# Attention, feed-forward, bidirectional delta-rule recurrence and mixture-of-experts block

A Trainium2 kernel in raw Bass, and a series of changes to it. Each change is traced through the code, then its result is given.

The kernel keeps its activations in one SBUF tensor, `arena`, and accumulates in the eight PSUM banks of `ps`. SP streams weights through a ring of six slots counted by `slot_full`, PE multiplies, ACT and DVE empty the banks, and Pool applies the rotary step and clears padding. After attention and a feed-forward block, a loop of `NQ` = 4 turns, 256 features each, runs the recurrence in two directions and two steps; an output projection, a router and a loop over pairs of experts follow. PE, ACT and DVE each run their own copy of the loop. Counting semaphores order them: `stage[name].ps` and `stage[name].sb` within a step, `in_par` and `head_done` between turns.

## The inputs

The reference program's inputs, by name, type and shape:

~~~text
x: float32 [1, 256, 1024]
positions: int32 [1, 256]
ln_mix: float32 [2, 1024]
ln_ffn: float32 [2, 1024]
a_wqkv: float32 [1, 1024, 9216]
a_qk_norm: float32 [1, 2, 3, 128]
a_wo: float32 [1, 1024, 1024]
b_mu: float32 [1, 8, 1024]
b_wrkv: float32 [1, 3, 1024, 1024]
b_w0: float32 [1, 2, 1024]
b_w1: float32 [1, 2, 1024, 64]
b_w2: float32 [1, 2, 64, 1024]
b_a0: float32 [1, 2, 1024]
b_a1: float32 [1, 2, 1024, 64]
b_a2: float32 [1, 2, 64, 1024]
b_g1: float32 [1, 1024, 128]
b_g2: float32 [1, 128, 1024]
b_kk: float32 [1, 1024]
b_ka: float32 [1, 1024]
b_rk: float32 [1, 1024]
b_lnx: float32 [1, 2, 1024]
b_wo: float32 [1, 1024, 1024]
c_wa: float32 [0, 1024, 544]
c_qa_norm: float32 [0, 384]
c_kva_norm: float32 [0, 128]
c_wq_b: float32 [0, 384, 1536]
c_wkv_b: float32 [0, 128, 2048]
c_qk_norm: float32 [0, 2, 96]
c_wo: float32 [0, 1024, 1024]
f_w13: float32 [1, 1024, 5632]
f_w2: float32 [1, 2816, 1024]
m_router: float32 [1, 1024, 8]
m_w13: float32 [1, 8, 1024, 7168]
m_w2: float32 [1, 8, 3584, 1024]
~~~

## The kernel

This version passes the check below. Parts that the changes do not touch are left out, as marked.

~~~python
import math
from contextlib import ExitStack, contextmanager
import numpy as np
import concourse.bass as bass
from concourse import mybir
F32 = mybir.dt.float32
I32 = mybir.dt.int32
ALU = mybir.AluOpType
ACT = mybir.ActivationFunctionType
AX = mybir.AxisListType.X
P = 128
D = 1024
S = 256
T = S // P
KB = D // P
EPS = 1e-6
NEG = -1e30
GROUPS = 3
HEAD = 128
ROT = 32
HG = 2
FF = 2816
FFE = 3584
EXPERTS = 8
RH = 64
RQ = 256
NQ = D // RQ
RHD = D // RH
LORA = 64
GN_EPS = 64e-5
DECAY = math.exp(-0.5)
BLK = 16
SLOT = 4096
R = 6
U_QKV = 18
U_AWO = 2
U_FF = 17
U_RKV = 6
U_BWO = 2
U_DENSE = U_QKV + U_AWO + U_FF + U_RKV + U_BWO
U_EXPERT = 21
C_ID = 0
C_FREQ = C_ID + P
C_TRI = C_FREQ + 16
C_TIE = C_TRI + 8 * P
C_HALF = C_TIE + 64
C_CEN = C_HALF + 2
C_ALL = C_CEN + 4 * P
# ... lines 49 to 76 left out
    def __init__(self, eng, sem):
        self.eng, self.sem, self.n, self.off = eng, sem, 0, 0
    def link(self, ins):
        self.n += 1
        ins.then_inc(self.sem, 1)
        self.eng.wait_ge(self.sem, self.off + self.n)
    @contextmanager
    def repeated(self, i, times, each):
        start, self.off = self.n, i * each
        yield
        assert self.n - start == each, f"links in a turn: {self.n - start}"
        self.n, self.off = start + each * times, 0
def ff_plan(groups, first):
    order, u = [], first
    pairs = -(-groups // 2)
    for p in range(pairs):
        for g in range(2 * p, min(2 * p + 2, groups)):
            order.append(("up", g, u)); u += 1
        if p:
            order.append(("down", p - 1, u)); u += 1
    order.append(("down", pairs - 1, u))
    return order
def build(nc, x_in, pos_in, const_in, mask_in, vec_in, rows_in, qk_rows, qk_cols, wqkv, awo, wrkv, w0, w1, w2, a0, a1, a2,
          g1, g2, bwo, fw13, fw2, router, mw13, mw2, out):
    ctx = ExitStack()
    with ctx:
        arena = ctx.enter_context(nc.sbuf_tensor("arena", [P, 53200], F32))
        ps = ctx.enter_context(nc.psum_tensor("ps", [P, 8, 512], F32))
        def sem(name):
            return ctx.enter_context(nc.semaphore(name))
        class Region:
            def __init__(self, at, end):
                self.at, self.end = at, end
            def take(self, *shape, parts=P):
                n = math.prod(shape)
                v = arena[0:parts, self.at:self.at + n]
                self.at += n
                assert self.at <= self.end, (self.at, self.end)
                if len(shape) > 1:
                    names = "abcd"[:len(shape)]
                    v = v.rearrange(f"p ({' '.join(names)}) -> p {' '.join(names)}",
                                    **{n: s for n, s in zip(names, shape)})
                return v
# ... lines 120 to 130 left out
        def tri(n):
            return const[:, C_TRI + n * P:C_TRI + (n + 1) * P]
# ... lines 133 to 150 left out
        sg = m.take(2, S)
        rw = m.take(KB, EXPERTS)
        logits = m.take(T, EXPERTS)
        comb = m.take(T, EXPERTS)
# ... lines 155 to 171 left out
        rows = m.take(5, RQ)
        mixo = m.take(T, D)
        kkn = m.take(T, RQ)
        y_sum = m.take(T, RQ)
        small = m.take(64)
        lent = Region(3 * SLOT, R * SLOT)
        def stream(m, lent):
# ... lines 179 to 212 left out
        sc_ps, masked, maxed, prob_rdy, pT_ps, pT_sb, o_ps, o_sb = (sem(n) for n in ("sc_ps", "masked", "maxed", "prob_rdy", "pT_ps", "pT_sb", "o_ps", "o_sb"))
        oT_ps, oT_sb = sem("oT_ps"), sem("oT_sb")
        wo_ps, x_done = sem("wo_ps"), sem("x_done")
        gu_ps, sg_sb, hid_sb, dn_ps, dn_taken = (sem(n) for n in ("gu_ps", "sg_sb", "hid_sb", "dn_ps", "dn_taken"))
        lg_ps, lg_sb, lg_ex, comb_ok = (sem(n) for n in ("lg_ps", "lg_sb", "lg_ex", "comb_ok"))
        in_lora, in_par, d_ready, mix_ready, mix_ps, mix_sb, ones_ok = (sem(n) for n in ("in_lora", "in_par", "d_ready", "mix_ready", "mix_ps", "mix_sb", "ones_ok"))
        rkv_ps, rkv_sb = sem("rkv_ps"), sem("rkv_sb")
        head_done = sem("head_done")
        kk_sq, kk_ss, kk_rt, kk_ok = (sem(n) for n in ("kk_sq", "kk_ss", "kk_rt", "kk_ok"))
        gate_ps, gn_ss, gn_rt = (sem(n) for n in ("gate_ps", "gn_ss", "gn_rt"))
        class Pair:
            def __init__(self, name):
                self.ps, self.sb = sem(name + "_ps"), sem(name + "_sb")
        def turn(c, d, each=1):
            return c * (2 * each) + (d - 1) * each
        STAGES = ["za", "cum", "end", "tA", "tB", "X", "gm", "D2", "D2T", "D4", "D4T", "G2", "D8", "G3", "G4",
                  "E", "ET", "E2", "E2T", "E4T", "z0", "z1", "z2", "z3", "u", "y", "st"]
        stage = {n: Pair(n) for n in STAGES}
        ops_ok = [sem(f"ops_ok{d}") for d in range(2)]
        ke_ok = [sem(f"ke_ok{d}") for d in range(2)]
        g1_ok = [sem(f"g1_ok{d}") for d in range(2)]
        ex_ok = [sem(f"ex_ok{d}") for d in range(2)]
        kd_ok = [sem(f"kd_ok{d}") for d in range(2)]
        in_router = sem("in_router")
        vq_ok, pad_ok = sem("vq_ok"), sem("pad_ok")
        block = ctx.enter_context(nc.Block())
        free = {}
        for u in range(U_QKV):
            free[u] = (proj_ready, 2 * u + 2)
        u0 = U_QKV
        for n in range(U_AWO):
            free[u0 + n] = (wo_ps, 2 * n + 2)
        u0 += U_AWO
        FF0 = u0
        plan0 = ff_plan(FF // 256, FF0)
        for kind, n, u in plan0:
            free[u] = (gu_ps, 2 * n + 2) if kind == "up" else (dn_ps, n + 1)
        u0 += U_FF
        RKV0 = u0
        for n in range(U_RKV):
            free[u0 + n] = (rkv_ps, 2 * n + 2)
        u0 += U_RKV
        BWO0 = u0
        for n in range(U_BWO):
# ... lines 257 to 259 left out
        GUE, DNE = 2 * (FFE // 256), FFE // 512
        def arrived(eng, u, rounds=0):
            eng.wait_ge(slot_full[u % R], rounds * 32 + (u // R + 1) * 32)
        def unit(u):
            return ring[u % R]
        free_e = {}
        for e in range(2):
            for kind, n, u in ff_plan(FFE // 256, MOE0 + e * U_EXPERT):
                free_e[u] = (gu_ps, GU0 + e * GUE + 2 * n + 2) if kind == "up" else (dn_ps, DN0 + e * DNE + n + 1)
        def wait_free_e(sp, u, i):
            w = u - R
            if w < MOE0 and isinstance(i, int):
                s, n = free[w]
                sp.wait_ge(s, n)
                return
            back = 0
            if w < MOE0:
                w, back = w + 2 * U_EXPERT, 1
            s, n = free_e[w]
            per = 2 * GUE if s is gu_ps else 2 * DNE
            sp.wait_ge(s, i * per + (n - back * per))
        @block.sync
        def _(sp):
            def halves(u, dst, src):
                for a, b in zip(dst, src):
                    sp.dma_start(a, b).then_inc(slot_full[u % R], 16)
            def square(u, w):
                s = unit(u).rearrange("p (k n) -> p k n", n=512)
                w = w.rearrange("(k p) n -> p k n", p=P)
                halves(u, (s[:, 0:4], s[:, 4:8]), (w[:, 0:4], w[:, 4:8]))
            def ff_unit(kind, u, w13, wd, ff, rows=512):
                if kind == "up":
                    s = unit(u).rearrange("p (k n) -> p k n", n=512)
                    halves(u, (s[:, :, 0:256], s[:, :, 256:512]), w13)
                else:
                    n = rows // P
                    s = unit(u)[:, 0:n * D].rearrange("p (k n) -> p k n", n=D)
                    halves(u, (s[:, 0:n // 2], s[:, n // 2:n]), (wd[:, 0:n // 2], wd[:, n // 2:n]))
            def wait_free(u):
                if u >= R:
                    s, n = free[u - R]
                    sp.wait_ge(s, n)
            sp.dma_start(x, x_in.rearrange("(t p) n -> p t n", p=P)).then_inc(in_x, 16)
            sp.dma_start(const, const_in).then_inc(in_const, 16)
            sp.dma_start(amask.rearrange("p t n -> p (t n)"), mask_in).then_inc(in_small, 16)
            sp.dma_start(vec, vec_in).then_inc(in_small, 16)
            sp.dma_start(qkc, qk_cols).then_inc(in_small, 16)
            sp.dma_start(qkr, qk_rows.partition_broadcast(P)).then_inc(in_small, 16)
            sp.dma_start(pos_i, pos_in).then_inc(in_small, 16)
            for u in range(U_QKV):
                hg, g, kind = u // 9, u % 9 // 3, u % 3
# ... lines 311 to 317 left out
            for kind, n, u in plan0:
# ... lines 319 to 323 left out
                else:
                    ff_unit(kind, u, None, fw2[r0:r1, :].rearrange("(k p) n -> p k n", p=P), FF, r1 - r0)
            sp.wait_ge(x_done, 4)
            for j, w in enumerate((w1[0], w1[1], a1[0], a1[1])):
                sp.dma_start(lw1[:, j], w.rearrange("(k p) n -> p k n", p=P)).then_inc(in_lora, 16)
            sp.dma_start(lg1, g1.rearrange("(k p) n -> p k n", p=P)).then_inc(in_lora, 16)
            for n in range(U_RKV):
                wait_free(RKV0 + n)
                square(RKV0 + n, wrkv[n // 2, :, (n % 2) * 512:(n % 2 + 1) * 512])
            def rest_unit(u):
                if u < MOE0:
                    square(u, bwo[:, (u - BWO0) * 512:(u - BWO0 + 1) * 512])
                else:
                    expert_unit(plan_e[u - MOE0], 0)
            plan_e = []
            for e in range(2):
                plan_e += [(e, *a) for a in ff_plan(FFE // 256, MOE0 + e * U_EXPERT)]
            def expert_unit(item, i):
                e, kind, n, u = item
                w13 = mw13[bass.ds(i * 2 + e, 1)].rearrange("e (k p) n -> p (e k) n", p=P)
                wd = mw2[bass.ds(i * 2 + e, 1)].rearrange("e (k p) n -> p (e k) n", p=P)
                c = n * 256
                if kind == "up":
                    ff_unit(kind, u, (w13[:, :, c:c + 256], w13[:, :, FFE + c:FFE + c + 256]), None, FFE)
                else:
                    ff_unit(kind, u, None, wd[:, 4 * n:4 * n + 4, :], FFE)
            for q in range(NQ):
                if q == 0:
                    sp.wait_ge(rkv_sb, 12)
                else:
                    sp.wait_ge(head_done, q)
                c = q * RQ
                for j, (w, b) in enumerate(((w2[0], w0[0]), (w2[1], w0[1]), (a2[0], a0[0]), (a2[1], a0[1]))):
                    sp.dma_start(par_l[0:LORA, j], w[:, c:c + RQ]).then_inc(in_par, 16)
                    sp.dma_start(par_l[LORA:LORA + 1, j], b[c:c + RQ].unsqueeze(0)).then_inc(in_par, 16)
                sp.dma_start(par_g, g2[:, c:c + RQ]).then_inc(in_par, 16)
                sp.dma_start(rows, rows_in[:, c:c + RQ].partition_broadcast(P)).then_inc(in_par, 16)
            for u in range(BWO0, BWO0 + R):
                if u % R >= 3:
                    sp.wait_ge(head_done, NQ)
                wait_free(u)
                rest_unit(u)
            first = BWO0 + R - MOE0
            for item in plan_e[first:]:
                wait_free_e(sp, item[3], 0)
                expert_unit(item, 0)
            with sp.Fori(1, EXPERTS // 2) as i:
                for item in plan_e:
                    wait_free_e(sp, item[3], i)
                    expert_unit(item, i)
            sp.wait_ge(dn_taken, 4 * EXPERTS + 4)
            sp.dma_start(out.rearrange("(t p) n -> p t n", p=P), x).then_inc(out_done, 16)
            sp.wait_ge(out_done, 16)
        @block.tensor
        def _(pe):
            mm = pe.matmul
            def run(o, pairs, **kw):
                for n, (a, b) in enumerate(pairs):
                    last = mm(o, a, b, start=(n == 0), stop=(n == len(pairs) - 1))
                return last
            def rms_transposes(n, src):
                pe.wait_ge(rms_xn, n * T + T)
                for b in range(4):
                    for f in range(2):
                        for t in range(T):
                            c = (2 * b + f) * P
                            last = pe.transpose(ps[:, b, f * S + t * P:f * S + (t + 1) * P], src[:, t, c:c + P], ident)
                    last.then_inc(rms_tp, 1)
            def back_transposes(src, bank0, done, wait):
                pe.wait_ge(*wait)
                for b in range(4):
                    for f in range(2):
                        for t in range(T):
                            c = (2 * b + f) * P
                            last = pe.transpose(ps[:, bank0 + b, f * S + t * P:f * S + (t + 1) * P], src[:, t, c:c + P], ident)
                    last.then_inc(done, 1)
            def out_projection(n0, u0, srcT, ready):
                pe.wait_ge(*ready)
                for n in range(2):
                    arrived(pe, u0 + n)
                    w = unit(u0 + n).rearrange("p (k n) -> p k n", n=512)
                    for t in range(T):
                        run(ps[:, 2 * n + t, :], [(srcT[:, k, t * P:(t + 1) * P], w[:, k, :]) for k in range(KB)]).then_inc(wo_ps, 1)
# ... lines 407 to 438 left out
            for hg in range(HG):
# ... lines 440 to 463 left out
                def scores(j):
                    h, t, c = j // 2, j % 2, hg * 8 + j
                    if c >= 2:
                        pe.wait_ge(masked, c - 1)
                    q = slice(t * P, (t + 1) * P)
                    run(ps[:, 4 + c % 2, 0:S], [(qT[:, 0, h, q], kT[:, 0, h, :])])
                    run(ps[:, 4 + c % 2, S:S + P], [(qT[:, 1, h, q], kT[:, 1, h, q])])
                    run(ps[:, 4 + c % 2, S + P:512], [(qT[:, 2, h, q], kT[:, 2, h, q])]).then_inc(sc_ps, 1)
                scores(0)
                for j in range(8):
# ... lines 474 to 486 left out
                    run(ps[:, 7, 0:HEAD], [(pT[:, c % 2, 0], v[:, 0, 0, hc]), (pT[:, c % 2, 1], v[:, 1, 0, hc]),
                                           (pT[:, c % 2, 2], v[:, t, 1, hc]), (pT[:, c % 2, 3], v[:, t, 2, hc])]).then_inc(o_ps, 1)
            back_transposes(attn, 0, oT_ps, (o_sb, 16))
            out_projection(0, U_QKV, oT, (oT_sb, 4))
            rms_transposes(1, attn)
            pe.wait_ge(rms_h, 16)
            ff_units(plan0, hT, 0, 0, 0, 0, 0, (rms_h, 16), FF % 512)
            rms_transposes(2, mx.rearrange("p a k s -> p a (k s)")[:, :, 0:D])
            pe.wait_ge(in_lora, 80)
            for j in range(8):
                pe.wait_ge(mix_ready, (j + 1) * KB)
                if j < 5:
                    m_rows = LORA if j < 4 else P
                    w = lw1[:, j] if j < 4 else lg1
                    if j >= 2:
                        pe.wait_ge(mix_sb, j - 1)
                    run(ps[0:m_rows, j % 2, 0:S], [(w[:, k, :], mx[:, j % 2, k, :]) for k in range(KB)]).then_inc(mix_ps, 1)
                else:
                    for n in range(2):
                        u = RKV0 + 2 * (j - 5) + n
                        arrived(pe, u)
                        w = unit(u).rearrange("p (k n) -> p k n", n=512)
                        for t in range(T):
                            c = 4 * (j - 5) + 2 * n + t
                            if c >= 2:
                                pe.wait_ge(rkv_sb, c - 1)
                            run(ps[:, 2 + c % 2, :], [(mx[:, j % 2, k, t * P:(t + 1) * P], w[:, k, :]) for k in range(KB)]).then_inc(rkv_ps, 1)
            pe.wait_ge(mix_sb, 5)
            pe.wait_ge(rkv_sb, 12)
            with pe.Fori(0, NQ) as q:
                pe.wait_ge(in_par, q * 160 + 160)
                for d in range(2):
                    b = 4 * d
                    pe.wait_ge(head_done, q)
                    for n in range(2):
                        for t in range(T):
                            last = run(ps[:, b + n, t * RQ:(t + 1) * RQ], [(loraT[2 * n + d][:, t * P:(t + 1) * P], par_l[:, 2 * n + d, :])])
                    last.then_inc(stage["za"].ps, 1)
                for d in range(2):
                    b = 4 * d
                    o = st[d]
                    pe.wait_ge(stage["za"].sb, turn(q + 1, d, 2))
                    cen = [const[:, C_CEN + (2 * d + n) * P:C_CEN + (2 * d + n + 1) * P] for n in range(2)]
                    for t in range(T):
                        for n in range(2):
                            last = run(ps[:, b + 2 + t, n * RQ:(n + 1) * RQ], [(cen[n], o["sig"][:, t, :])])
                    last.then_inc(stage["cum"].ps, 1)
                    run(ps[:, b, 0:RQ], [(tri(LS if d == 0 else US), o["sig"][:, d, :])])
                    for pr in range(2):
                        last = run(ps[:, b, RQ + pr:RQ + pr + 1], [(o["sig"][:, 1 - d, pr * P:(pr + 1) * P], const[:, C_HALF + d:C_HALF + d + 1])])
                    last.then_inc(stage["end"].ps, 1)
                for s in range(2):
                    k = q * 2 + (s + 1)
                    def need(d, name):
                        pe.wait_ge(stage[name].sb, turn(k, d))
                    def four(d, name, bank, of, by, width=P):
                        for h in range(4):
                            last = run(ps[:, 4 * d + bank, h * width:(h + 1) * width], [(of[:, h, :], by(h))])
                        last.then_inc(stage[name].ps, 1)
                    def tile(d):
                        return s if d == 0 else 1 - s
# ... lines 548 to 563 left out
                        o, b = st[d], 4 * d
                        need(d, "tA")
                        pe.wait_ge(stage["tB"].sb, turn(k, d, 2))
                        for h in range(4):
                            last = run(ps[:, b + 2, h * P:(h + 1) * P], [(o["AR"][:, h // 2, 0, :], o["BK"][:, h, 0, :])])
                        last.then_inc(stage["X"].ps, 1)
                    for h in range(4):
                        for d in range(2):
                            o, b = st[d], 4 * d
                            bank = b + (3, 0, 1, 3)[h]
                            if h == 0 and s:
                                pe.wait_ge(stage["y"].sb, turn(k - 1, d))
                            if h == 3:
                                pe.wait_ge(stage["gm"].sb, q * 16 + (8 * s + d + 1))
                            ar = o["AR"][:, h // 2].rearrange("p a b -> p (a b)")
                            run(ps[:, bank, 0:2 * P], [(o["BK"][:, h, 0, :], ar)])
                            run(ps[:, bank, 2 * P:4 * P], [(o["BK"][:, h, 1, :], ar)]).then_inc(stage["gm"].ps, 1)
                    for d in range(2):
                        o = st[d]
                        pe.wait_ge(stage["X"].sb, turn(k, d, 2))
                        pe.wait_ge(stage["gm"].sb, q * 16 + (8 * s + d + 7))
                        four(d, "D2", 0, o["DT"], lambda h: o["D"][:, h, :])
                        four(d, "D2T", 1, o["D"], lambda h: o["DT"][:, h, :])
                    for d in range(2):
                        o = st[d]
                        need(d, "D2"); need(d, "D2T")
                        pe.wait_ge(g1_ok[d], k)
                        four(d, "D4", 2, o["D2T"], lambda h: o["D2"][:, h, :])
                        four(d, "D4T", 3, o["D2"], lambda h: o["D2T"][:, h, :])
                        four(d, "G2", 0, o["D2"], lambda h: o["G"][:, h, :])
                    for d in range(2):
                        o = st[d]
                        need(d, "D4"); need(d, "D4T")
                        four(d, "D8", 1, o["DT"], lambda h: o["D"][:, h, :])
                        need(d, "G2")
                        four(d, "G3", 2, o["D"], lambda h: o["G"][:, h, :])
                    for d in range(2):
                        o = st[d]
                        need(d, "D8"); need(d, "G3")
                        four(d, "G4", 3, o["D2"], lambda h: o["G"][:, h, :])
                    for d in range(2):
                        o = st[d]
                        need(d, "G4")
                        four(d, "E", 0, o["G"], lambda h: o["Mo"][:, h, :])
                        four(d, "ET", 1, o["Mo"], lambda h: o["G"][:, h, :])
                    for d in range(2):
                        o = st[d]
                        need(d, "E"); need(d, "ET")
                        four(d, "E2", 2, o["D"], lambda h: o["D2T"][:, h, :])
                        four(d, "E2T", 3, o["D2T"], lambda h: o["D"][:, h, :])
# ... lines 614 to 617 left out
                    def value(t, h):
                        return kkn[:, t, h * RH:(h + 1) * RH]
# ... lines 620 to 637 left out
                        o, t = st[d], tile(d)
                        need(d, "u")
                        for h in range(4):
                            u = o["z"][1][:, h * RH:(h + 1) * RH]
                            pairs = [(o["gm"][:, h, 3, :], value(t, h)), (o["gm"][:, h, 1, :], u)]
                            if s:
                                pairs.append((o["AR"][:, h // 2, 1, :], o["S0"][:, h, :]))
                            last = run(ps[:, 4 * d + 3, h * RH:(h + 1) * RH], pairs)
                        last.then_inc(stage["y"].ps, 1)
                        if not s:
                            pe.wait_ge(ke_ok[d], q * 2 + 2)
                            for h in range(4):
                                pr, r = h // 2, slice(h % 2 * RH, h % 2 * RH + RH)
                                c = slice(h * RH, (h + 1) * RH)
                                last = run(ps[r, 4 * d, pr * RH:(pr + 1) * RH],
                                           [(o["ke"][:, c], value(t, h)), (o["be"][:, c], o["z"][1][:, c])])
                            last.then_inc(stage["st"].ps, 1)
                for t in range(T):
                    last = run(ps[:, 1, t * RQ:(t + 1) * RQ], [(sgT[:, t * P:(t + 1) * P], par_g)])
                last.then_inc(gate_ps, 1)
            back_transposes(mixo, 0, oT_ps, (head_done, NQ))
            out_projection(1, BWO0, moT, (oT_sb, 8))
            rms_transposes(3, mixo)
            pe.wait_ge(rms_h, 32)
            pe.wait_ge(in_router, 16)
            for t in range(T):
                last = run(ps[:, 4, t * EXPERTS:(t + 1) * EXPERTS], [(hT[:, k, t * P:(t + 1) * P], rw[:, k, :]) for k in range(KB)])
            last.then_inc(lg_ps, 1)
            with pe.Fori(0, EXPERTS // 2) as i:
                for e in range(2):
                    ff_units(ff_plan(FFE // 256, MOE0 + e * U_EXPERT), hT, GU0 + e * GUE, 0, i * 7, i * 2 * GUE, 0,
                             (dn_taken, i * 8 + (4 * e + 4)), 512)
        @block.scalar
        def _(act):
            steps = Steps(act, act_step)
            def rms_squares(n, junk):
                for t in range(T):
                    if t:
                        act.wait_ge(rms_ss, n * T + t)
                    act.activation(junk, x[:, t, :], ACT.Square, accum_out=stat[:, 4 * n + t:4 * n + t + 1]).then_inc(rms_ss, 1)
                act.wait_ge(rms_ms, n + 1)
                act.activation(stat[:, 4 * n + 2:4 * n + 4], stat[:, 4 * n:4 * n + 2], ACT.Sqrt).then_inc(rms_rt, 1)
            def ff_gates(groups, gu0, off):
                for c in range(gu0, gu0 + 2 * groups):
                    act.wait_ge(gu_ps, off + (c + 1))
                    if not (isinstance(off, int) and c < 2):
                        act.wait_ge(hid_sb, off + (c - 1))
                    act.activation(sg[:, c % 2, :], ps[:, c % 4, 0:S], ACT.Silu).then_inc(sg_sb, 1)
# ... lines 686 to 692 left out
                def move(j):
                    kind, g, t = j // 2 % 3, j // 6, j % 2
                    if kind < 2:
                        c = hg * 12 + g * 4 + j % 6
                        act.wait_ge(qkT_ps, c + 1)
                        act.activation((qT, kT)[kind][:, g, :, t * P:(t + 1) * P],
                                       ps[:, 2 + c % 2, :].rearrange("p (h n) -> p h n", h=4), ACT.Copy,
                                       scale=qkc[:, kind * 3 + g:kind * 3 + g + 1]).then_inc(qkT_sb, 1)
# ... lines 701 to 721 left out
            for b in range(4):
                act.wait_ge(oT_ps, b + 1)
                for f in range(2):
                    last = act.activation(oT[:, 2 * b + f, :].rearrange("p (l q r) -> p r q l", q=4, r=4),
# ... lines 726 to 741 left out
            act.wait_ge(pad_ok, 4)
            with act.Fori(0, NQ) as q:
                act.wait_ge(kk_ss, q + 1)
                act.activation(small[:, 8:16], small[:, 0:8], ACT.Sqrt).then_inc(kk_rt, 1)
                for d in range(2):
                    o, b = st[d], 4 * d
# ... lines 748 to 761 left out
                    def out_of(d, name, bank, dst, width=512):
                        act.wait_ge(stage[name].ps, turn(k, d))
                        act.activation(dst, ps[:, 4 * d + bank, 0:width], ACT.Copy).then_inc(stage[name].sb, 1)
# ... lines 765 to 779 left out
                act.wait_ge(gn_ss, q + 1)
                act.activation(small[:, 32:40], small[:, 24:32], ACT.Sqrt).then_inc(gn_rt, 1)
            for b in range(4):
                act.wait_ge(oT_ps, 5 + b)
                act.activation(moT[:, 2 * b:2 * b + 2, :].rearrange("p a s -> p (a s)"), ps[:, b, :], ACT.Copy).then_inc(oT_sb, 1)
            act.wait_ge(x_done, 8)
# ... lines 786 to 792 left out
        def _(dve):
            steps = Steps(dve, dve_step)
            link = steps.link
            def attend(hg, j, c):
                h, t = j // 2, j % 2
                b = 32 + 2 * (c % 2)
                dve.wait_ge(prob_rdy, c + 1)
                link(dve.reciprocal(stat[:, b + 1:b + 2], stat[:, b + 1:b + 2]))
                dve.wait_ge(o_ps, c + 1)
                col = hg * 512 + h * HEAD
                dve.tensor_scalar(attn[:, t, col:col + HEAD], ps[:, 7, 0:HEAD], stat[:, b + 1:b + 2], None, ALU.mult).then_inc(o_sb, 1)
# ... lines 804 to 819 left out
            def ff_products(groups, gu0, off, hid_of):
                for c in range(gu0, gu0 + 2 * groups):
                    dve.wait_ge(sg_sb, off + (c + 1))
                    n = c - gu0
                    w = hid_of + n // 4 - 1
                    if n % 4 == 0 and not (isinstance(off, int) and w < 1):
                        dve.wait_ge(dn_ps, off_dn(off, w))
                    dve.tensor_tensor(hid[:, n // 4 % 2, n % 4, :], sg[:, c % 2, :], ps[:, c % 4, S:2 * S], ALU.mult).then_inc(hid_sb, 1)
            def off_dn(off, w):
                return w if isinstance(off, int) else off[1] + w
# ... lines 830 to 848 left out
            PI = 3.1415925
# ... lines 850 to 889 left out
            def add_to_x(n0):
                for n in range(4):
                    h, t = n // 2, n % 2
                    dve.wait_ge(wo_ps, n0 + n + 1)
                    dve.tensor_tensor(x[:, t, h * 512:(h + 1) * 512], x[:, t, h * 512:(h + 1) * 512], ps[:, n, :], ALU.add).then_inc(x_done, 1)
# ... lines 895 to 908 left out
            dve.tensor_tensor(d_b[:, :, 0:S - 1], hR[:, :, 1:S], hR[:, :, 0:S - 1], ALU.subtract).then_inc(d_ready, 1)
            dve.tensor_scalar(d_b[:, :, S - 1:S], hR[:, :, S - 1:S], -1.0, None, ALU.mult).then_inc(d_ready, 1)
            dve.wait_ge(d_ready, 4)
            dve.tensor_tensor(d_c, d_f, d_b, ALU.add).then_inc(d_ready, 1)
            dve.wait_ge(d_ready, 5)
            dve.tensor_scalar(d_c, d_c, 0.5, None, ALU.mult).then_inc(d_ready, 1)
            for j in range(4):
                dve.memset(loraT[j][LORA:LORA + 1, :], 1.0).then_inc(ones_ok, 1)
            dve.wait_ge(d_ready, 6)
            for j, (mu, src) in enumerate(((4, d_f), (5, d_b), (6, d_f), (7, d_b), (3, d_c), (0, d_c), (1, d_c), (2, d_c))):
                if j == 2 or j == 3 or j == 4 or j == 5 or j == 6:
                    dve.wait_ge(mix_ps, j - 1)
                elif j == 7:
                    dve.wait_ge(rkv_ps, 4)
                for k in range(KB):
                    dve.scalar_tensor_tensor(mx[:, j % 2, k, :], src[:, k, :], vec[:, 32 + mu * KB + k:33 + mu * KB + k], hR[:, k, :],
                                             ALU.mult, ALU.add).then_inc(mix_ready, 1)
            dve.wait_ge(rkv_sb, 12)
            dve.wait_ge(rkv_ps, 12)
            dve.wait_ge(pad_ok, 4)
            with dve.Fori(0, NQ) as q:
                with steps.repeated(q, NQ, LINKS):
                    qs = bass.ds(q * RQ, RQ)
                    dve.wait_ge(in_par, q * 160 + 160)
                    row = [rows[:, n, :].unsqueeze(1).broadcast_to([P, T, RQ]) for n in range(5)]
                    r_, k_, v_ = (rkv[:, n, :, qs] for n in range(3))
                    def heads(a):
                        return a.rearrange("p t (h n) -> p t h n", n=RH)
                    def per_head(n):
                        return small[:, n:n + 8].rearrange("p (t h) -> p t h", t=T)
                    def spread(n):
                        return per_head(n).unsqueeze(3).broadcast_to([P, T, 4, RH])
                    link(dve.tensor_tensor(kkn, k_, row[0], ALU.mult))
                    link(dve.tensor_tensor(w_, kkn, kkn, ALU.mult))
                    dve.tensor_reduce(per_head(0), heads(w_), AX, ALU.add).then_inc(kk_ss, 1)
                    dve.wait_ge(kk_rt, q + 1)
                    link(dve.tensor_scalar(small[:, 8:16], small[:, 8:16], 1e-12, None, ALU.max))
                    link(dve.reciprocal(small[:, 8:16], small[:, 8:16]))
                    link(dve.tensor_tensor(heads(kkn), heads(kkn), spread(8), ALU.mult))
                    for d in range(2):
                        o = st[d]
# ... lines 950 to 965 left out
                    for s in range(2):
                        k = q * 2 + (s + 1)
                        def bank(d, n, width=512):
                            return ps[:, 4 * d + n, 0:width]
                        def ready(d, name):
                            dve.wait_ge(stage[name].ps, turn(k, d))
                        def four(a):
                            return a.rearrange("p (h n) -> p h n", h=4)
                        def over(mask):
                            return tri(mask).unsqueeze(1).broadcast_to([P, 4, P])
                        for d in range(2):
                            o = st[d]
                            ready(d, "X")
                            dve.tensor_tensor(o["D"], four(bank(d, 2)), over((L16, U16)[d]), ALU.mult).then_inc(stage["X"].sb, 1)
                            dve.tensor_tensor(o["Mo"], four(bank(d, 2)), over((LOFF, UOFF)[d]), ALU.mult).then_inc(stage["X"].sb, 1)
                        for h in range(4):
                            for d in range(2):
                                o = st[d]
                                b = ps[:, 4 * d + (3, 0, 1, 3)[h], :].rearrange("p (a n) -> p a n", a=4)
                                dve.wait_ge(stage["gm"].ps, q * 16 + (8 * s + 2 * h + d + 1))
                                incl = tri((UI, LI)[d])
                                strict = tri((US, LS)[d])
                                dve.tensor_tensor(o["DT"][:, h, :], b[:, 0], tri((U16, L16)[d]), ALU.mult)
                                dve.tensor_tensor(o["gm"][:, h, 2, :], b[:, 2], strict, ALU.mult)
                                dve.tensor_tensor(o["gm"][:, h, 1::2, :], b[:, 1::2], incl.unsqueeze(1).broadcast_to([P, 2, P]), ALU.mult).then_inc(stage["gm"].sb, 1)
                        for d in range(2):
                            o = st[d]
                            dve.wait_ge(stage["gm"].sb, q * 16 + (8 * s + d + 7))
                            dve.tensor_tensor(o["G"], o["DT"], ident.unsqueeze(1).broadcast_to([P, 4, P]), ALU.add).then_inc(g1_ok[d], 1)
                        before = g1_ok
                        for name, b in (("G2", 0), ("G3", 2), ("G4", 3)):
                            for d in range(2):
                                o = st[d]
                                ready(d, name)
                                if before is g1_ok:
                                    dve.wait_ge(g1_ok[d], k)
                                else:
                                    dve.wait_ge(stage[before].sb, turn(k, d))
                                dve.tensor_tensor(o["G"], four(bank(d, b)), o["G"], ALU.add).then_inc(stage[name].sb, 1)
                            before = name
                        for name, b, src, dst, before in (("z2", 3, 1, 2, "z1"), ("z3", 1, 2, 0, "z2"), ("u", 2, 0, 1, "z3")):
                            for d in range(2):
                                o = st[d]
                                ready(d, name)
                                dve.wait_ge(stage[before].sb, turn(k, d))
                                dve.tensor_tensor(o["z"][dst], bank(d, b, RQ), o["z"][src], ALU.add).then_inc(stage[name].sb, 1)
                        for d in range(2):
                            o = st[d]
                            t = s if d == 0 else 1 - s
                            ready(d, "y")
# ... lines 1016 to 1027 left out
                    link(dve.tensor_reduce(per_head(16), heads(y), AX, ALU.add))
                    link(dve.tensor_scalar(small[:, 16:24], small[:, 16:24], 1.0 / RH, None, ALU.mult))
                    link(dve.tensor_tensor(heads(y), heads(y), spread(16), ALU.subtract))
                    link(dve.tensor_tensor(w_, y, y, ALU.mult))
                    link(dve.tensor_reduce(per_head(24), heads(w_), AX, ALU.add))
                    dve.tensor_scalar(small[:, 24:32], small[:, 24:32], 1.0 / RH, GN_EPS, ALU.mult, ALU.add).then_inc(gn_ss, 1)
                    link(dve.tensor_tensor(b_, st[0]["kd"], st[1]["kd"], ALU.add))
                    link(dve.tensor_tensor(b_, b_, r_, ALU.mult))
# ... lines 1036 to 1038 left out
                    dve.wait_ge(gn_rt, q + 1)
                    link(dve.reciprocal(small[:, 32:40], small[:, 32:40]))
                    link(dve.tensor_tensor(heads(y), heads(y), spread(32), ALU.mult))
                    link(dve.tensor_tensor(y, y, row[3], ALU.mult))
                    link(dve.tensor_tensor(y, y, row[4], ALU.add))
                    link(dve.tensor_tensor(y, y, b_, ALU.add))
                    dve.wait_ge(gate_ps, q + 1)
                    dve.tensor_tensor(mixo[:, :, qs], y, ps[:, 1, :].rearrange("p (t n) -> p t n", t=T), ALU.mult).then_inc(head_done, 1)
            add_to_x(4)
            dve.wait_ge(x_done, 8)
            rms_rest(3, mixo, 3, hT)
            dve.wait_ge(lg_ps, 1)
            link(dve.tensor_copy(logits, ps[:, 4, 0:2 * EXPERTS].rearrange("p (t e) -> p t e", t=T)))
# ... lines 1052 to 1085 left out
        def _(pool):
            pool.wait_ge(tables, 5)
            pool.wait_ge(in_small, 80)
            n_step = 0
            def link(ins):
                nonlocal n_step
                n_step += 1
                ins.then_inc(pool_step, 1)
                pool.wait_ge(pool_step, n_step)
            for hg in range(HG):
                for j in range(18):
                    c, kind, g, t = hg * 18 + j, j // 2 % 3, j // 6, j % 2
                    if kind == 2:
                        continue
                    n = hg * 12 + g * 4 + j % 6
                    pool.wait_ge(proj_taken, c + 1)
                    q = qn[:, n % 2, :, 0:ROT]
                    a, b1, b2 = rope_tmp[:, 0], rope_tmp[:, 1], rope_tmp[:, 2]
                    def along(r):
                        return r.unsqueeze(1).broadcast_to([P, 4, r.shape[-1]])
                    link(pool.tensor_tensor(a, q, along(qkr[:, kind * 3 + g, :]), ALU.mult))
                    pool.tensor_tensor(b1, a, along(cs[:, 0, t, :]), ALU.mult)
                    pool.tensor_tensor(b2[:, :, 0:16], a[:, :, 16:32], along(cs[:, 1, t, 0:16]), ALU.mult)
                    link(pool.tensor_tensor(b2[:, :, 16:32], a[:, :, 0:16], along(cs[:, 1, t, 16:32]), ALU.mult))
                    pool.tensor_tensor(q, b1, b2, ALU.add).then_inc(rope_ready, 1)
            pool.wait_ge(rkv_ps, 12)
            for d in range(2):
                pool.memset(st[d]["BK"], 0.0).then_inc(pad_ok, 1)
                pool.memset(st[d]["S0"], 0.0).then_inc(pad_ok, 1)
            pool.wait_ge(head_done, NQ)
            pool.dma_start(rw, router.rearrange("(k p) n -> p k n", p=P)).then_inc(in_router, 16)
LINKS = 26
def kernel(**inputs):
    import concourse.bacc as bacc
    from concourse.bass_utils import run_bass_kernel_spmd
    a = {n: np.asarray(v) for n, v in inputs.items()}
    def by_feature(v):
        return v.reshape(-1, KB, P).transpose(2, 0, 1).reshape(P, -1)
    qk = a["a_qk_norm"][0]
    given = {
        "x": a["x"][0],
        "pos": a["positions"][0].reshape(16, 4, 4).transpose(2, 1, 0).reshape(T, P).T,
        "const": constants()[0],
        "mask": constants()[1],
        "vec": by_feature(np.concatenate([a["ln_mix"], a["ln_ffn"], a["b_mu"][0]])),
        "rows": np.concatenate([a["b_kk"], a["b_ka"], a["b_rk"], a["b_lnx"][0]]),
        "qk_rows": qk[:, :, :ROT].reshape(6, ROT),
        "qk_cols": qk.reshape(6, HEAD).T,
        "wqkv": a["a_wqkv"][0], "awo": a["a_wo"][0], "wrkv": a["b_wrkv"][0], "w0": a["b_w0"][0], "w1": a["b_w1"][0],
        "w2": a["b_w2"][0], "a0": a["b_a0"][0], "a1": a["b_a1"][0], "a2": a["b_a2"][0], "g1": a["b_g1"][0],
        "g2": a["b_g2"][0], "bwo": a["b_wo"][0], "fw13": a["f_w13"][0], "fw2": a["f_w2"][0],
        "router": a["m_router"][0], "mw13": a["m_w13"][0], "mw2": a["m_w2"][0],
    }
    given = {n: np.ascontiguousarray(v) for n, v in given.items()}
    nc = bacc.Bacc("TRN2", target_bir_lowering=False, num_devices=1)
    args = [nc.dram_tensor(n, v.shape, mybir.dt.from_np(v.dtype), kind="ExternalInput").ap() for n, v in given.items()]
    out = nc.dram_tensor("out", (S, D), F32, kind="ExternalOutput").ap()
    build(nc, *args, out)
    r = run_bass_kernel_spmd(nc, [given], core_ids=[0])
    return r.results[0]["out"].reshape(1, S, D)
~~~

## The check

Each version is built for the chip and then run in the instruction-level simulator with its race detector on. The run must end, and the outputs must be finite and agree with the reference within bounds. A version can fail by a data race (a PSUM bank conflict among them), a semaphore race, a deadlock, NaN or inf, wrong values, a read of memory that it has not written, or a refusal by the build. The simulator fills memory that was never written with NaN and refuses most reads of bytes that still belong to an earlier tile.

## Change 1, to the kernel above

~~~diff
--- before.py
+++ after.py
@@ -230,10 +230,10 @@
         stage = {n: Pair(n) for n in STAGES}
         ops_ok = [sem(f"ops_ok{d}") for d in range(2)]
         ke_ok = [sem(f"ke_ok{d}") for d in range(2)]
+        dt_ok = [sem(f"dt_ok{d}") for d in range(2)]
         g1_ok = [sem(f"g1_ok{d}") for d in range(2)]
         ex_ok = [sem(f"ex_ok{d}") for d in range(2)]
         kd_ok = [sem(f"kd_ok{d}") for d in range(2)]
-        in_router = sem("in_router")
         vq_ok, pad_ok = sem("vq_ok"), sem("pad_ok")
         block = ctx.enter_context(nc.Block())
         free = {}
@@ -581,15 +581,16 @@
                     for d in range(2):
                         o = st[d]
                         pe.wait_ge(stage["X"].sb, turn(k, d, 2))
+                        pe.wait_ge(dt_ok[d], k)
                         pe.wait_ge(stage["gm"].sb, q * 16 + (8 * s + d + 7))
                         four(d, "D2", 0, o["DT"], lambda h: o["D"][:, h, :])
                         four(d, "D2T", 1, o["D"], lambda h: o["DT"][:, h, :])
                     for d in range(2):
                         o = st[d]
                         need(d, "D2"); need(d, "D2T")
-                        pe.wait_ge(g1_ok[d], k)
                         four(d, "D4", 2, o["D2T"], lambda h: o["D2"][:, h, :])
                         four(d, "D4T", 3, o["D2"], lambda h: o["D2T"][:, h, :])
+                        pe.wait_ge(g1_ok[d], k)
                         four(d, "G2", 0, o["D2"], lambda h: o["G"][:, h, :])
                     for d in range(2):
                         o = st[d]
@@ -659,7 +660,7 @@
             out_projection(1, BWO0, moT, (oT_sb, 8))
             rms_transposes(3, mixo)
             pe.wait_ge(rms_h, 32)
-            pe.wait_ge(in_router, 16)
+            pe.wait_ge(in_lora, 96)
             for t in range(T):
                 last = run(ps[:, 4, t * EXPERTS:(t + 1) * EXPERTS], [(hT[:, k, t * P:(t + 1) * P], rw[:, k, :]) for k in range(KB)])
             last.then_inc(lg_ps, 1)
@@ -992,6 +993,7 @@
                             o = st[d]
                             dve.wait_ge(stage["gm"].sb, q * 16 + (8 * s + d + 7))
                             dve.tensor_tensor(o["G"], o["DT"], ident.unsqueeze(1).broadcast_to([P, 4, P]), ALU.add).then_inc(g1_ok[d], 1)
+                            dve.nop().then_inc(dt_ok[d], 1)
                         before = g1_ok
                         for name, b in (("G2", 0), ("G3", 2), ("G4", 3)):
                             for d in range(2):
@@ -1113,7 +1115,7 @@
                 pool.memset(st[d]["BK"], 0.0).then_inc(pad_ok, 1)
                 pool.memset(st[d]["S0"], 0.0).then_inc(pad_ok, 1)
             pool.wait_ge(head_done, NQ)
-            pool.dma_start(rw, router.rearrange("(k p) n -> p k n", p=P)).then_inc(in_router, 16)
+            pool.dma_start(rw, router.rearrange("(k p) n -> p k n", p=P)).then_inc(in_lora, 16)
 LINKS = 26
 def kernel(**inputs):
     import concourse.bacc as bacc
~~~

The change adds `dt_ok`, raised by a DVE `nop` and awaited before `D2`, moves PE's `g1_ok` wait to just before `G2`, and replaces `in_router` with further counts on `in_lora`. Two things are to be checked: whether every write of `o["DT"]` has completed before `D2` and `D2T` read it, and whether the semaphores that `build` now allocates fit the number available.

DVE's `o["DT"][:, h, :]` product carries no increment; the product into `o["gm"][:, h, 2, :]` follows, and a third raises `stage["gm"].sb`. Counting by `h`, then `d`, `8 * s + d + 7` is the third product of `h` = 3. PE awaits that product's increment before `D2`, as in the kernel above, which passes the check. `D2` and `D2T` read finished bytes.

`build` gains two semaphores and loses `in_router`; those declared or named in the printed code number 131, against the 256 on the core, of which some are reserved. The number of semaphores is harmless.

Another reader of these `o["DT"]` bytes decides: DVE's add into `o["G"]`, which raises `g1_ok[d]`. `D8` reads `o["DT"]` after `need(d, "D4T")`, so ACT's copy of `D4T` overwrites it. That copy awaits `stage["D4T"].ps`, which PE now raises before `pe.wait_ge(g1_ok[d], k)`. `dt_ok` cannot replace it: the skill's PSUM page says a `nop` increment can fire while the preceding engine instruction is in flight. ACT's write races with the add's read.

Verdict: it fails with a data race.

Result: the version failed with a data race.

~~~text
RaceCondition: Single-core race (core 0)
WRITE(arena) without proper synchronization with prior op READ(arena) which is DVE instruction #398, but this WRITE is only synchronized with DVE instructions through #397.
Prior Instruction I-6229 : DVE TensorTensor wait:S[gm_sb]>=R[DVE_tmp_6216] out=[dt.float32@arena_set+45434:[[53200, 128], [1, 512]]] in=[dt.float32@arena_set+17920:[[53200, 128], [1, 512]], dt.float32@arena_set+26624:[[53200, 128], [0, 4], [1, 128]]] op=AluOpType.add  update:S[g1_ok0]++1
Current Instruction I-4964 : ACT Activation wait:S[D4T_ps]>=R[Activation_tmp_4941] out=[dt.float32@arena_set+17920:[[53200, 128], [1, 512]]] in=[dt.float32@ps_set+1536:[[4096, 128], [1, 512]], 0, 1, 0] func=ActivationFunctionType.Copy  update:S[D4T_sb]++1
~~~

## Change 2, to the kernel above

~~~diff
--- before.py
+++ after.py
@@ -351,7 +351,7 @@
                 if q == 0:
                     sp.wait_ge(rkv_sb, 12)
                 else:
-                    sp.wait_ge(head_done, q)
+                    sp.wait_ge(head_done, q + 1)
                 c = q * RQ
                 for j, (w, b) in enumerate(((w2[0], w0[0]), (w2[1], w0[1]), (a2[0], a0[0]), (a2[1], a0[1]))):
                     sp.dma_start(par_l[0:LORA, j], w[:, c:c + RQ]).then_inc(in_par, 16)
@@ -360,7 +360,7 @@
                 sp.dma_start(rows, rows_in[:, c:c + RQ].partition_broadcast(P)).then_inc(in_par, 16)
             for u in range(BWO0, BWO0 + R):
                 if u % R >= 3:
-                    sp.wait_ge(head_done, NQ)
+                    sp.wait_ge(head_done, NQ + 1)
                 wait_free(u)
                 rest_unit(u)
             first = BWO0 + R - MOE0
@@ -517,7 +517,7 @@
                 pe.wait_ge(in_par, q * 160 + 160)
                 for d in range(2):
                     b = 4 * d
-                    pe.wait_ge(head_done, q)
+                    pe.wait_ge(head_done, q + 1)
                     for n in range(2):
                         for t in range(T):
                             last = run(ps[:, b + n, t * RQ:(t + 1) * RQ], [(loraT[2 * n + d][:, t * P:(t + 1) * P], par_l[:, 2 * n + d, :])])
@@ -655,7 +655,7 @@
                 for t in range(T):
                     last = run(ps[:, 1, t * RQ:(t + 1) * RQ], [(sgT[:, t * P:(t + 1) * P], par_g)])
                 last.then_inc(gate_ps, 1)
-            back_transposes(mixo, 0, oT_ps, (head_done, NQ))
+            back_transposes(mixo, 0, oT_ps, (head_done, NQ + 1))
             out_projection(1, BWO0, moT, (oT_sb, 8))
             rms_transposes(3, mixo)
             pe.wait_ge(rms_h, 32)
@@ -926,6 +926,7 @@
             dve.wait_ge(rkv_sb, 12)
             dve.wait_ge(rkv_ps, 12)
             dve.wait_ge(pad_ok, 4)
+            dve.memset(small, 0.0).then_inc(head_done, 1)
             with dve.Fori(0, NQ) as q:
                 with steps.repeated(q, NQ, LINKS):
                     qs = bass.ds(q * RQ, RQ)
@@ -1112,7 +1113,7 @@
             for d in range(2):
                 pool.memset(st[d]["BK"], 0.0).then_inc(pad_ok, 1)
                 pool.memset(st[d]["S0"], 0.0).then_inc(pad_ok, 1)
-            pool.wait_ge(head_done, NQ)
+            pool.wait_ge(head_done, NQ + 1)
             pool.dma_start(rw, router.rearrange("(k p) n -> p k n", p=P)).then_inc(in_router, 16)
 LINKS = 26
 def kernel(**inputs):
~~~

The change clears `small` with a DVE memset that increments `head_done` before the head loop, and raises the printed waits on `head_done` by one. Two things are to be checked: whether every wait on `head_done` still stands for the same finished head, and whether the memset of `small` is ordered against all other accesses to those bytes.

`head_done` is raised once by `dve.memset(small, 0.0)` and once by the `mixo` product that closes each of the `NQ` = 4 turns, five in all. The memset gives only 1, so a value of `q + 1` requires `q` finished heads, and `NQ + 1` = 5 requires all four. PE's first wait, for 1, is met by the memset, which waits on `rkv_sb`, `rkv_ps` and `pad_ok` and on no head. SP's first ten loads need no head either and bring `in_par` to 160, so head 0 can run and SP's wait for 2 is met. Each printed wait keeps its meaning and is reachable.

The other printed accesses to `small` are inside the loop. DVE's first, the `tensor_reduce` into `per_head(0)`, follows the memset on a strict FIFO queue, with two `link` calls between that each await completion. ACT's first `Sqrt` of the loop waits for that reduce through `kk_ss`. SP's loads at that time fill `par_l`, `par_g` and `rows`, and no PE operand is `small`. The memset is ordered before every one of those accesses, and its waits for `rkv_ps` at 12 and `pad_ok` at 4 put it after PE's last matmul in front of the loop and after Pool's last memset.

Verdict: it passes the check.

Result: the version passed the check.

## Change 3, on top of change 2

~~~diff
--- before.py
+++ after.py
@@ -517,7 +517,7 @@
                 pe.wait_ge(in_par, q * 160 + 160)
                 for d in range(2):
                     b = 4 * d
-                    pe.wait_ge(head_done, q + 1)
+                    pe.wait_ge(head_done, q)
                     for n in range(2):
                         for t in range(T):
                             last = run(ps[:, b + n, t * RQ:(t + 1) * RQ], [(loraT[2 * n + d][:, t * P:(t + 1) * P], par_l[:, 2 * n + d, :])])
~~~

The change lowers PE's wait on `head_done` at the top of the head loop from `q + 1` to `q`. Two things are to be checked: whether the `za` matmuls write their `ps` banks only after DVE's last read of `ps[:, 1, :]` for the previous head, and whether `in_par` reaches `q * 160 + 160` only after that head is finished.

DVE's last read of `ps[:, 1, :]` in a turn is the `mixo` product, and that instruction itself raises `head_done`. With the memset's one increment, finishing `q` heads gives `q + 1`, so PE's own wait for `q` covers only `q - 1` heads. Before it, however, PE executes `pe.wait_ge(in_par, q * 160 + 160)`, so the `za` matmuls into bank 1 depend on that count.

SP issues ten loads per turn, eight into `par_l` and one each into `par_g` and `rows`, each worth 16: 160 per turn. For `q` from 1 to 3 all ten stand behind `sp.wait_ge(head_done, q + 1)`. The loads of turns 0 to `q - 1` total only `q * 160`, and those of turn `q + 1` wait for `q + 2`. The count `q * 160 + 160` therefore needs every load of turn `q`, issued after `q` heads had finished, and the bank is free.

At `q` = 0 there is no earlier head. The lower wait, for 0 as in the kernel above, drops only the memset of `small` and what DVE awaited before it, while `za` reads `loraT` and `par_l`. Nothing loses its order.

Verdict: it passes the check.

Result: the version passed the check.
